# A change to a kernel

A Trainium2 kernel in Tile for eight cores. Each change is traced through the code before it is run; then its result is given, and at the end why.

## The inputs

From the reference program:

~~~python
D_MODEL = 1024
BATCH = 1
SEQ = 1024
DEPTH = 1
HEAD_DIM = 64
N_HEADS_DIL = 8
N_HEADS_FOX = 8
D_DIL = N_HEADS_DIL * HEAD_DIM
D_FOX = N_HEADS_FOX * HEAD_DIM
D_MIX = D_DIL + D_FOX
D_IN = 3 * D_DIL + 3 * D_FOX + N_HEADS_FOX
DILATED_BRANCHES = ((128, 1), (512, 4), (2048, 16))
SEG = 128
BLOCK_Q = 128
N_BUCKETS = 32
MAX_DISTANCE = 2048
N_GROUPS = 4
EXPERTS_PER_GROUP = 8
N_EXPERTS = N_GROUPS * EXPERTS_PER_GROUP
TOP_K_IN_GROUP = 2
D_EXPERT = 256
EPS = 1e-6
SCALE = HEAD_DIM ** -0.5
NEG_INF = -1e30
kernel_name = "hymba_dilated_fox_hmoe_layer"
_drawn_inputs = setup_float32
def setup_float32(seed: int = 0) -> dict:
    key = jax.random.key(0)
    ks = jax.random.split(key, 20)
    f32 = jnp.float32
    nrm = lambda k, shape, s: jax.random.normal(k, shape, f32) * s
    return {
        "x": nrm(ks[0], (BATCH, SEQ, D_MODEL), 1.0),
        "w_in": nrm(ks[1], (DEPTH, D_MODEL, D_IN), D_MODEL ** -0.5),
        "b_forget": 2.0 + nrm(ks[2], (DEPTH, N_HEADS_FOX), 0.5),
        "attn_norm": 1.0 + nrm(ks[3], (DEPTH, D_MODEL), 0.02),
        "out_norm_dil": 1.0 + nrm(ks[4], (DEPTH, D_DIL), 0.02),
        "out_norm_fox": 1.0 + nrm(ks[5], (DEPTH, D_FOX), 0.02),
        "w_out": nrm(ks[6], (DEPTH, D_MIX, D_MODEL), D_MIX ** -0.5),
        "ffn_norm": 1.0 + nrm(ks[7], (DEPTH, D_MODEL), 0.02),
        "w_router_group": nrm(ks[8], (DEPTH, D_MODEL, N_GROUPS), D_MODEL ** -0.5),
        "b_router_group": nrm(ks[9], (DEPTH, N_GROUPS), 0.01),
        "w_router_expert": nrm(ks[10], (DEPTH, D_MODEL, N_EXPERTS), D_MODEL ** -0.5),
        "b_router_expert": nrm(ks[11], (DEPTH, N_EXPERTS), 0.01),
        "w_expert_gate": nrm(ks[12], (DEPTH, N_EXPERTS, D_MODEL, D_EXPERT), D_MODEL ** -0.5),
        "w_expert_up": nrm(ks[13], (DEPTH, N_EXPERTS, D_MODEL, D_EXPERT), D_MODEL ** -0.5),
        "w_expert_down": nrm(ks[14], (DEPTH, N_EXPERTS, D_EXPERT, D_MODEL), D_EXPERT ** -0.5),
        "rel_bias": nrm(ks[15], (N_BUCKETS, N_HEADS_DIL), 0.5),
        "final_norm": 1.0 + nrm(ks[16], (D_MODEL,), 0.02),
    }
def setup_float32(seed=0):
    import zlib
    import numpy as np
    out = dict(_drawn_inputs(seed))
    spreads = {}
    factors = {'out_norm_dil': 3.134,
     'out_norm_fox': 3.173,
     'ffn_norm': 2.757,
     'b_router_group': 6.914,
     'b_router_expert': 4.002,
     'final_norm': 2.867}
    for name, (base, spread) in spreads.items():
        noise = np.random.default_rng([zlib.crc32(name.encode()), seed]).standard_normal(out[name].shape)
        drawn = base * np.exp(spread * noise) if base else spread * noise
        out[name] = __import__('jax').numpy.asarray(drawn.astype(out[name].dtype))
    for name, factor in factors.items():
        out[name] = (out[name] * factor).astype(out[name].dtype)
    return out
def setup_inputs():
    return {k: jnp.asarray(v).astype(jnp.bfloat16) for k, v in setup_float32(0).items()}
~~~

## The kernel

This version passes the check below. Parts that the changes do not touch are left out, as marked.

~~~python
import math
import numpy as np
import ml_dtypes
import concourse.bass as bass
from concourse import mybir
dt = mybir.dt
ALU = mybir.AluOpType
ACT = mybir.ActivationFunctionType
AX = mybir.AxisListType
BF, F16, F32, U32 = dt.bfloat16, dt.float16, dt.float32, dt.uint32
ALL = ("core_a", "core_b", "hbm")
GROUPS = [list(range(8))]
DBG = None
def input_shard_spec():
    return {
        "w_expert_gate": (None, ALL, None, None),
        "w_expert_up": (None, ALL, None, None),
        "w_expert_down": (None, ALL, None, None),
    }
def _bucket_tables():
    d = np.arange(-127, 1025)
    dc = np.maximum(d, 1).astype(np.float32)
    large = 16 + (np.log(dc / np.float32(16)) / np.float32(math.log(2048 / 16)) * np.float32(16)).astype(np.int32)
    bucket = np.where(d < 16, np.maximum(d, 0), np.minimum(large, 31))
    onehot = np.zeros((32, 1152), np.float32)
    onehot[bucket, np.arange(1152)] = 1.0
    onehot[:, d < 0] = 0.0
    cnt = ((d <= 128).astype(int) + ((d % 4 == 0) & (d <= 512)) + (d % 16 == 0)).astype(np.float64)
    logc = np.where((d >= 0) & (cnt > 0), np.log(np.maximum(cnt, 1)), -1e30).astype(np.float32)
    return onehot, logc[None, :]
def kernel(tc, ins, outs):
    nc = tc.nc
    pid = nc.partition_id()
    V, A, G, PE, SP = nc.vector, nc.scalar, nc.gpsimd, nc.tensor, nc.sync
    bf = ml_dtypes.bfloat16
    def dbg(name, ap):
        if DBG is not None and name in DBG:
            SP.dma_start(out=DBG[name], in_=ap)
# ... lines 39 to 43 left out
    iota_np = np.tile(np.arange(128, dtype=np.float32)[None, :], (128, 1))
# ... lines 45 to 57 left out
    with (
        tc.sbuf_pool(name="per", bufs=1) as per,
        tc.tile_pool(name="dram", bufs=1, space=bass.MemoryType.DRAM) as dram,
    ):
        def P(shape, dtype, name, bufs=1):
            return per.tile(shape, dtype, name=name, tag=name, bufs=bufs)
# ... lines 64 to 67 left out
        def T(shape, dtype, name, bufs=1):
            return a.tile(shape, dtype, name=name, tag=name, bufs=bufs)
# ... lines 70 to 73 left out
        def load_w(eng, i, k0=0, k1=8):
            eng.dma_start(
                out=wraw[:, k0:k1, i * 64 : (i + 1) * 64],
                in_=w_in[0, k0 * 128 : k1 * 128, bass.ds(pid * 64 + offs[i], 64)].rearrange("(k p) c -> p k c", p=128),
            )
        def load_xT(hf, k0, nk):
            SP.dma_start_transpose(
                out=xT[:, k0 : k0 + nk, hf * 512 : (hf + 1) * 512],
                in_=x_in[0, hf * 512 : (hf + 1) * 512, k0 * 128 : (k0 + nk) * 128],
            )
# ... lines 84 to 99 left out
        SP.dma_start(out=cbf[:], in_=cbf_d[:, :])
        load_xT(0, 6, 2)
        SP.dma_start(out=xo[:], in_=x_in[0, bass.ds(pid * 128, 128), :])
# ... lines 103 to 105 left out
        SP.dma_start(out=oh[:], in_=oh_d[:, :])
        SP.dma_start(out=lc[:], in_=lc_d[:, :])
# ... lines 108 to 113 left out
        SP.dma_start(out=ch[:], in_=ch_d[:, :])
        ident, striu, onesb, mN = (cbf[:, i * 128 : (i + 1) * 128] for i in range(4))
        identf, ntriuf, nonesf = (P([128, 128], F32, n) for n in ("identf", "ntriuf", "nonesf"))
        padrow = P([128, 1], F32, "padrow")
        iota, valsc, identh = ch[:, 0:128], ch[:, 128:224], ch[:, 224:352]
        QH, QL, KH, KL = (P([128, 1024], BF, n) for n in ("QH", "QL", "KH", "KL"))
        VR, VL = P([128, 8, 128], F16, "VR"), P([128, 8, 128], F16, "VL")
        W = P([128, 1024], F32, "W")
        NB = P([128, 1024], F32, "NB")
# ... lines 123 to 126 left out
        nhalf = P([128, 8], F32, "nhalf")
        G.memset(nhalf[:], -0.5)
        bv = dram.tile([1, 1152], F32, name="bv", tag="bv")
        Y = [dram.tile([1152, 512], BF, name=f"Y{c}", tag=f"Y{c}") for c in range(2)]
        H2 = dram.tile([1024, 1024], BF, name="H2", tag="H2")
        whi = T([128, 8, 385], BF, "whi")
        wlo = T([128, 8, 385], BF, "wlo")
        an = T([128, 8], F32, "an")
        V.tensor_copy(an[:], anb[:])
        def wprep(c0, c1, eng):
            for k in range(8):
                A.activation(out=whi[:, k, c0:c1], in_=wraw[:, k, c0:c1], func=ACT.Copy, scale=an[:, k : k + 1])
                eng.scalar_tensor_tensor(out=wlo[:, k, c0:c1], in0=wraw[:, k, c0:c1], scalar=an[:, k : k + 1], in1=whi[:, k, c0:c1], op0=ALU.mult, op1=ALU.subtract)
        rown = T([128, 2], F32, "rown")
        rrow = T([128, 128], F32, "rrow")
# ... lines 142 to 156 left out
        def acc():
            return pss.tile([128, 512], F32, name="s", tag="s")
        def bank(pool, name):
            return pool.tile([128, 512], F32, name=name, tag=name)
        def token_rstd():
# ... lines 162 to 169 left out
            with tc.collective(replica_groups=GROUPS, shared_outs=[rbc[:], rstd[:]], sems=2) as cc:
                i0 = cc.remote_dma_broadcast_einops(rbc[:], rrow[:], remote_sem=cc.sems[0], repeat="R p c -> S p R c")
                i1 = cc.remote_dma_broadcast_einops(rstd[:], rown[:, 1:2], remote_sem=cc.sems[1], repeat="R p c -> S p R c")
                cc.wait_inc(cc.sems[0], i0, acquire=[rbc[:]])
                cc.wait_inc(cc.sems[1], i1, acquire=[rstd[:]])
            V.scalar_tensor_tensor(out=ntriuf[:], in0=striu, scalar=-1.0, in1=ident, op0=ALU.mult, op1=ALU.subtract)
            G.memset(nonesf[:], -1.0)
        def qkproj(hf):
            sl = slice(hf * 512, (hf + 1) * 512)
            pp = [acc(), acc()]
            for k in range(8):
                for c in range(2):
                    for j, w in enumerate([whi, wlo]):
                        PE.matmul(pp[c][:], w[:, k, c * 128 : (c + 1) * 128], xT[:, k, sl], start=(k == 0 and j == 0), stop=(k == 7 and j == 1))
            return pp
        def qkout(hf, pp):
            sl = slice(hf * 512, (hf + 1) * 512)
            rb_ = rbc[:, hf * 4 : hf * 4 + 4].rearrange("p r c -> p (r c)")
            t32 = [T([128, 512], F32, f"t32{c}") for c in range(2)]
            for c in range(2):
                V.scalar_tensor_tensor(out=t32[c][:], in0=pp[c][:], scalar=0.125 if c == 0 else 1.0, in1=rb_, op0=ALU.mult, op1=ALU.mult)
            for c, H in enumerate([QH, KH]):
                A.copy(H[:, sl], t32[c][:])
            for c, (H, L) in enumerate([(QH, QL), (KH, KL)]):
                (V if hf == 0 else G).tensor_tensor(out=L[:, sl], in0=t32[c][:], in1=H[:, sl], op=ALU.subtract)
        def vproj(tp):
            ps = pspt.tile([128, 2, 256], F32, name="pt", tag="pt")
            for u in range(2):
                t = tp * 2 + u
                for k in range(8):
                    for j, w in enumerate([whi, wlo]):
                        PE.matmul(ps[:, u, 0:129], xT[:, k, t * 128 : (t + 1) * 128], w[:, k, 256:385], start=(k == 0 and j == 0), stop=(k == 7 and j == 1))
            return ps
        def vout(tp, ps):
            for u in range(2):
                t = tp * 2 + u
                A.activation(out=VR[:, t, :], in_=ps[:, u, 0:128], func=ACT.Copy, scale=rstd[:, t, 0:1])
                V.scalar_tensor_tensor(out=VL[:, t, :], in0=ps[:, u, 0:128], scalar=rstd[:, t, 0:1], in1=VR[:, t, :], op0=ALU.mult, op1=ALU.subtract)
            V.tensor_tensor(out=zf[:, tp * 2 : tp * 2 + 2], in0=ps[:, :, 128], in1=rstd[:, tp * 2 : tp * 2 + 2, 0], op=ALU.mult)
        def fgate(hf):
            sl = slice(hf * 4, hf * 4 + 4)
            z = zf[:, sl]
            V.tensor_scalar(out=z, in0=z, scalar1=bfo[:, 0:1], scalar2=None, op0=ALU.add)
            za = T([128, 4], F32, "za", bufs=2)
            V.scalar_tensor_tensor(out=za[:], in0=z, scalar=-1.0, in1=z, op0=ALU.mult, op1=ALU.max)
            yield
            A.activation(out=za[:], in_=za[:], func=ACT.Exp, scale=-1.0)
            A.activation(out=za[:], in_=za[:], func=ACT.Ln, bias=1.0)
            yield
            V.scalar_tensor_tensor(out=lf[:, sl], in0=z, scalar=0.0, in1=za[:], op0=ALU.min, op1=ALU.subtract)
            yield
            pr = acc()
            ts_ = osum(1)[:, 7, 0:4]
            PE.matmul(ts_, nonesf[:], lf[:, sl], start=True, stop=True)
            for tt in range(4):
                PE.matmul(pr[:, tt * 128 : (tt + 1) * 128], lf[:, hf * 4 + tt : hf * 4 + tt + 1].broadcast_to([128, 128]), ntriuf[:], start=True, stop=True)
            yield
            V.tensor_tensor_scan(out=inc[:, sl], data0=one4[:], data1=ts_, initial=0.0 if hf == 0 else inc[:, 3:4], op0=ALU.mult, op1=ALU.add)
            V.tensor_tensor(out=exc[:, sl], in0=inc[:, sl], in1=ts_, op=ALU.subtract)
            yield
            for tt in range(4):
                t = hf * 4 + tt
                A.activation(out=NB[:, t * 128 : (t + 1) * 128], in_=pr[:, tt * 128 : (tt + 1) * 128], func=ACT.Identity, bias=exc[:, t : t + 1])
            yield
        def biasvec():
            bvs = T([1, 1152], F32, "bvs")
            for c0 in range(0, 1152, 384):
                pb = bank(pso, "o")
                PE.matmul(pb[0:1, 0:384], rb[:], oh[:, c0 : c0 + 384], start=True, stop=True)
                V.tensor_tensor(out=bvs[:, c0 : c0 + 384], in0=pb[0:1, 0:384], in1=lc[:, c0 : c0 + 384], op=ALU.add)
            SP.dma_start(out=bv[:, :], in_=bvs[:])
            SP.dma_start(out=W[:], in_=bass.AP(bv.tensor, bv.offset, [[1, 128], [1, 1024]]))
        STEPS = [
            [(0, 0)], [(0, 1)], [(0, 2), (1, 0)], [(0, 7), (1, 1)], [(0, 6), (1, 2)],
            [(0, 5), (1, 7)], [(0, 4), (1, 6)], [(0, 3), (1, 5)], [(1, 4)], [(1, 3)],
        ]
        def osum(h):
            if h not in opsum:
                opsum[h] = pso.tile([128, 8, 64], F32, name="o", tag="o")
            return opsum[h]
        bank_of, t_of, p_of, pt_of, ps_of, opsum = {}, {}, {}, {}, {}, {}
        def chunk(I, ci):
            n = (I + 1) * 128
            return (ci * 512, min(512, n - ci * 512)) if ci * 512 < n else None
        def s_mm(k, ci):
            work = [(h, I, chunk(I, ci)) for h, I in STEPS[k] if chunk(I, ci)]
            for h, I, _ in work:
                bank_of[h, I, ci] = acc()
            for j, (q_, k_) in enumerate([(QH, KH), (QL, KH), (QH, KL)]):
                for h, I, (c0, w) in work:
                    r = slice(h * 64, h * 64 + 64)
                    last = h == 1 and c0 + w == (I + 1) * 128
                    PE.matmul(bank_of[h, I, ci][:, 0:w], q_[r, I * 128 : (I + 1) * 128], k_[r, c0 : c0 + w], start=(j == 0), stop=(j == 2 and not last))
            for h, I, (c0, w) in work:
                if h == 1 and c0 + w == (I + 1) * 128:
                    PE.matmul(bank_of[h, I, ci][:, w - 128 : w], ident, mN, start=False, stop=True)
        def s_max(k, ci):
            for h, I in STEPS[k]:
                if not chunk(I, ci):
                    continue
                c0, w = chunk(I, ci)
                if ci == 0:
                    t_of[h, I] = at.tile([128, 1024], F32, name=f"t{h}", tag=f"t{h}", bufs=2)
                xlo = I * 128 + 127 - (c0 + w - 1)
                b_ = W[:, xlo : xlo + w][:, ::-1] if h == 0 else NB[:, c0 : c0 + w]
                V.tensor_tensor_reduce(
                    out=t_of[h, I][:, c0 : c0 + w], in0=bank_of[h, I, ci][:, 0:w], in1=b_, scale=-1.0,
                    scalar=3e38 if ci == 0 else md[:, h, I, 0:1], op0=ALU.add, op1=ALU.min,
                    accum_out=md[:, h, I, ci : ci + 1],
                )
        def s_exp(k):
            for h, I in STEPS[k]:
                n, ci = (I + 1) * 128, 1 if I >= 4 else 0
                p = p_of[h, I] = at.tile([128, 1024], F16, name=f"p{h}", tag=f"p{h}", bufs=3)
                A.activation(out=p[:, 0:n], in_=t_of[h, I][:, 0:n], func=ACT.Exp, scale=-1.0, bias=md[:, h, I, ci : ci + 1], accum_out=den[:, h, I : I + 1])
        def p_tr(h, I):
            pt = pt_of[h, I] = pspt.tile([128, 8, 128], F16, name="pt", tag="pt")
            for J in range(I + 1):
                PE.transpose(pt[:, J, :], p_of[h, I][:, J * 128 : (J + 1) * 128], identh)
        def p_ev(h, I):
            ps = ps_of[h, I] = at.tile([128, 8, 128], F16, name="pts", tag="pts", bufs=3)
            (A.copy if h == 1 and I >= 5 else V.tensor_copy)(ps[:, 0 : I + 1], pt_of[h, I][:, 0 : I + 1])
        def p_pv(h, I):
            o = osum(h)
            for J in range(I + 1):
                for v_ in (VR, VL):
                    PE.matmul(o[:, I, :], ps_of[h, I][:, J, :], v_[:, J, h * 64 : (h + 1) * 64], start=(J == 0 and v_ is VR), stop=(J == I and v_ is VL))
        def p_norm(h, I):
            for sl in {2: [slice(0, 3)], 5: [slice(5, 8)], 3: [slice(3, 5)]}.get(I, []):
                V.reciprocal(out=rden[:, h, sl], in_=den[:, h, sl])
                V.tensor_tensor(out=osend[h][:, sl], in0=opsum[h][:, sl], in1=rden[:, h, sl].unsqueeze(2).broadcast_to([128, sl.stop - sl.start, 64]), op=ALU.mult)
        def step(k, between=lambda i: None):
            u = STEPS[k]
            nx = k + 2 if k + 2 < len(STEPS) else None
            p_tr(*u[0])
            if nx:
                s_mm(nx, 0)
            p_ev(*u[0])
            between(0)
            if len(u) > 1:
                p_tr(*u[1])
            if nx:
                s_max(nx, 0)
            p_pv(*u[0])
            if nx:
                s_mm(nx, 1)
            if len(u) > 1:
                p_ev(*u[1])
            p_norm(*u[0])
            between(1)
            if nx:
                s_max(nx, 1)
                s_exp(nx)
            if len(u) > 1:
                p_pv(*u[1])
                p_norm(*u[1])
            between(2)
        fz = T([128, 512], BF, "fz")
        V.memset(fz[:], 0.0)
        for _ in range(14):
            fl = acc()
            PE.matmul(fl[:], fz[:, 0:128], fz[:], start=True, stop=True)
        wprep(0, 256, V)
        pp0 = qkproj(0)
# ... lines 334 to 336 left out
        g2 = P([128, 2, 4], F32, "g2")
# ... lines 338 to 341 left out
        fgb = P([128, 1024], BF, "fgb")
        SP.dma_start(out=fgb[:], in_=ins["ffn_norm"][0:1, :].partition_broadcast(128))
        ngb = P([128, 1024], BF, "ngb")
        SP.dma_start(out=ngb[:], in_=ins["final_norm"][:].unsqueeze(0).partition_broadcast(128))
        brt = P([128, 36], BF, "brt")
        SP.dma_start(out=brt[:, 0:4], in_=ins["b_router_group"][0:1, :].partition_broadcast(128))
        SP.dma_start(out=brt[:, 4:36], in_=ins["b_router_expert"][0:1, :].partition_broadcast(128))
# ... lines 349 to 355 left out
        G.tensor_tensor(out=wrf[:], in0=wr[:], in1=fgc[:].unsqueeze(2).broadcast_to([128, 8, 36]), op=ALU.mult)
        zt = P([128, 1024], BF, "zt")
# ... lines 358 to 367 left out
        wo = at.tile([128, 8, 1024], BF, name="wo", tag="wo")
        G.tensor_copy(wo[0:1, 0, 0:1], KH[0:1, 0:1])
        SP.dma_start(out=wo[:], in_=ins["w_out"][0].rearrange("(k p) c -> p k c", p=128))
# ... lines 371 to 381 left out
        vout(1, v1)
        fg0, fg1 = fgate(0), None
        next(fg0)
        next(fg0)
        s_max(1, 0)
        s_exp(1)
        v2 = vproj(2)
        next(fg0)
        next(fg0)
        vout(2, v2)
        next(fg0)
        next(fg0)
        step(0)
        v3 = vproj(3)
        fg1 = fgate(1)
        step(1, lambda i: (vout(3, v3), next(fg1), next(fg1)) if i == 1 else None)
        next(fg1)
        step(2, lambda i: next(fg1) if i < 2 else next(fg1))
        pa.__exit__(None, None, None)
        pb_ = tc.sbuf_pool(name="pb", bufs=1, reuse_waits="tile")
        b = pb_.__enter__()
        def B(shape, dtype, name, bufs=1):
            return b.tile(shape, dtype, name=name, tag=name, bufs=bufs)
        coll = tc.collective(replica_groups=GROUPS, shared_outs=[orecv[0][:], orecv[1][:]], sems=2)
        cc = coll.__enter__()
        V.tensor_scalar(out=padrow[:], in0=valsc[:, 0:1], scalar1=1024.0, scalar2=None, op0=ALU.add)
        def send_o(h):
            inc_ = cc.remote_dma_broadcast_einops(orecv[h][:], osend[h][:], remote_sem=cc.sems[h], rearrange="R p S c -> S p R c")
            cc.wait_inc(cc.sems[h], inc_, acquire=[orecv[h][:]])
        for k in range(3, 10):
            step(k, lambda i: send_o(0) if i == 1 and k == 7 else send_o(1) if i == 2 and k == 9 else None)
        coll.__exit__(None, None, None)
        x1 = B([128, 1024], F32, "x1")
        x1a = B([128, 1024], F32, "x1a")
        ssq3 = B([128, 6], F32, "ssq3")
        rst3 = B([128, 4], F32, "rst3")
        OH = [B([128, 2, 4, 128], BF, f"OH{h}") for h in range(2)]
        pos = B([128, 32], F32, "pos")
        pos2 = B([128, 32, 2], F16, "pos2")
        vals = B([128, 8, 4, 3], F16, "vals")
        x1T = B([128, 8, 128], F32, "x1T")
        def m3():
            return bank(pso, "o")
        def tp3():
            return pspt.tile([128, 4, 128], F32, name="pt", tag="pt")
        if True:
            def osplit(h):
                tp = tp3()
                of_ = orecv[h][:].rearrange("p r c -> p (r c)")
                for k in range(4):
                    PE.transpose(tp[:, k, :], of_[:, k * 128 : (k + 1) * 128], identf[:])
                for k in range(4):
                    A.activation(out=OH[h][:, 0, k, :], in_=tp[:, k, :], func=ACT.Copy, scale=g2[:, h, k : k + 1])
                    V.scalar_tensor_tensor(out=OH[h][:, 1, k, :], in0=tp[:, k, :], scalar=g2[:, h, k : k + 1], in1=OH[h][:, 0, k, :], op0=ALU.mult, op1=ALU.subtract)
            def onorm(h):
                junk3 = B([128, 8, 64], BF, "junk3", bufs=2)
                A.activation(out=junk3[:], in_=orecv[h][:], func=ACT.Square, accum_out=ssq3[:, h : h + 1])
                G.tensor_scalar(out=ssq3[:, h : h + 1], in0=ssq3[:, h : h + 1], scalar1=1.0 / 512, scalar2=eps_c, op0=ALU.mult, op1=ALU.add)
                G.tensor_tensor(out=rst3[:, h : h + 1], in0=ssq3[:, h : h + 1], in1=nhalf[:, 0:1], op=ALU.pow)
            def oproj(h, c, j):
                for k in range(4):
                    PE.matmul(yps[h][c][:], OH[h][:, j, k, :], wo[:, h * 4 + k, c * 512 : (c + 1) * 512], start=(j == 0 and k == 0), stop=(j == 1 and k == 3))
            def resid(c):
                cs = slice(c * 512, (c + 1) * 512)
                V.scalar_tensor_tensor(out=x1a[:, cs], in0=yps[0][c][:], scalar=rst3[:, 0:1], in1=xo[:, cs], op0=ALU.mult, op1=ALU.add)
            for c in range(2):
                SP.dma_start(out=Y[c][:, :].rearrange("(b p) c -> p b c", p=128), in_=zt[:, 0:512].unsqueeze(1).broadcast_to([128, 9, 512]))
            yps = [[acc(), acc()], [acc(), acc()]]
            osplit(0)
            onorm(0)
# ... lines 452 to 462 left out
            for c in range(2):
                cs = slice(c * 512, (c + 1) * 512)
                V.scalar_tensor_tensor(out=x1[:, cs], in0=yps[1][c][:], scalar=rst3[:, 1:2], in1=x1a[:, cs], op0=ALU.mult, op1=ALU.add)
                junk4 = B([128, 512], BF, "junk4", bufs=2)
                tp = tp3()
                for k in range(4):
                    PE.transpose(tp[:, k, :], x1[:, (c * 4 + k) * 128 : (c * 4 + k + 1) * 128], identf[:])
                if c == 0:
                    oproj(1, 1, 1)
                A.activation(out=junk4[:], in_=x1[:, cs], func=ACT.Square, accum_out=ssq3[:, 2 + c : 3 + c])
                A.copy(x1T[:, c * 4 : c * 4 + 4], tp[:])
                if c == 0:
                    G.tensor_scalar(out=ssq3[:, 4:5], in0=ssq3[:, 2:3], scalar1=1.0 / 1024, scalar2=eps_c, op0=ALU.mult, op1=ALU.add)
            manual.__exit__(None, None, None)
            dbg("x1", x1[:])
            V.scalar_tensor_tensor(out=ssq3[:, 5:6], in0=ssq3[:, 3:4], scalar=1.0 / 1024, in1=ssq3[:, 4:5], op0=ALU.mult, op1=ALU.add)
            G.tensor_tensor(out=rst3[:, 2:3], in0=ssq3[:, 5:6], in1=nhalf[:, 0:1], op=ALU.pow)
            u1 = B([128, 512], F32, "u1")
            V.tensor_tensor(out=u1[:], in0=x1[:, 512:1024], in1=fgb[:, 512:1024], op=ALU.mult)
            h2 = [B([128, 512], BF, f"h2{c}") for c in range(2)]
            msk = B([128, 8, 4], BF, "msk")
            cwl = B([128, 8, 4], F32, "cwl")
            coll = tc.collective(replica_groups=GROUPS, shared_outs=[H2[:, :], msk[:], cwl[:]], sems=4)
            cc = coll.__enter__()
            pl = m3()
            for k in range(8):
                PE.matmul(pl[:, 0:36], x1T[:, k, :], wrf[:, k, :], start=(k == 0), stop=(k == 7))
            lg = B([128, 36], F32, "lg")
            V.scalar_tensor_tensor(out=lg[:], in0=pl[:, 0:36], scalar=rst3[:, 2:3], in1=brt[:], op0=ALU.mult, op1=ALU.add)
            V.scalar_tensor_tensor(out=h2[0][:], in0=x1[:, 0:512], scalar=rst3[:, 2:3], in1=fgb[:, 0:512], op0=ALU.mult, op1=ALU.mult)
            A.activation(out=h2[1][:], in_=u1[:], func=ACT.Copy, scale=rst3[:, 2:3])
            inca = cc.remote_dma_broadcast_einops(H2[:, 0:512], h2[0][:], remote_sem=cc.sems[0], repeat="R p c -> S (R p) c")
            dbg("lg", lg[:])
            sc = B([128, 16], F32, "sc")
            V.reduce_max(out=sc[:, 0:1], in_=lg[:, 0:4], axis=AX.X)
            V.tensor_scalar(out=sc[:, 1:2], in0=sc[:, 0:1], scalar1=-1.0, scalar2=None, op0=ALU.mult)
            ge = B([128, 4], F32, "ge")
            A.activation(out=ge[:], in_=lg[:, 0:4], func=ACT.Exp, bias=sc[:, 1:2], accum_out=sc[:, 2:3])
            pen = B([128, 4], F32, "pen")
            V.tensor_scalar(out=pen[:], in0=lg[:, 0:4], scalar1=sc[:, 0:1], scalar2=-1e30, op0=ALU.is_lt, op1=ALU.mult)
            sel = B([128, 4, 8], F32, "sel")
            V.tensor_tensor(out=sel[:], in0=lg[:, 4:36].rearrange("p (g e) -> p g e", g=4), in1=pen[:].unsqueeze(2).broadcast_to([128, 4, 8]), op=ALU.add)
            selv = sel[:].rearrange("p g e -> p (g e)")
            top = B([128, 8], F32, "top")
            V.max(out=top[:], in_=selv)
            smask = B([128, 32], BF, "smask")
            V.tensor_scalar(out=smask[:], in0=selv, scalar1=top[:, 1:2], scalar2=None, op0=ALU.is_ge)
            incm = cc.remote_dma_broadcast_einops(msk[:], smask[:], remote_sem=cc.sems[3], rearrange="R t (S e) -> S t R e")
            cc.wait_inc(cc.sems[3], incm, acquire=[msk[:]])
            V.tensor_scalar(out=sc[:, 3:4], in0=top[:, 0:1], scalar1=-1.0, scalar2=None, op0=ALU.mult)
            ee = B([128, 32], F32, "ee")
            A.activation(out=ee[:], in_=selv, func=ACT.Exp, bias=sc[:, 3:4])
            warm = B([128, 1], F32, "warm")
            A.activation(out=warm[:], in_=ee[:, 0:1], func=ACT.Silu)
            cw = B([128, 32], F32, "cw")
            V.scalar_tensor_tensor(out=cw[:], in0=selv, scalar=top[:, 1:2], in1=ee[:], op0=ALU.is_ge, op1=ALU.mult, accum_out=sc[:, 4:5])
            V.tensor_tensor(out=sc[:, 5:6], in0=sc[:, 4:5], in1=sc[:, 2:3], op=ALU.mult)
            V.reciprocal(out=sc[:, 6:7], in_=sc[:, 5:6])
            V.tensor_scalar(out=cw[:], in0=cw[:], scalar1=sc[:, 6:7], scalar2=None, op0=ALU.mult)
            dbg("cw", cw[:])
            incc = cc.remote_dma_broadcast_einops(cwl[:], cw[:], remote_sem=cc.sems[2], rearrange="R t (S e) -> S t R e")
            incb = cc.remote_dma_broadcast_einops(H2[:, 512:1024], h2[1][:], remote_sem=cc.sems[1], repeat="R p c -> S (R p) c")
            cc.wait_inc(cc.sems[2], incc, acquire=[cwl[:]])
            cc.wait_inc(cc.sems[0], inca, acquire=[H2[:, 0:512]])
            cc.wait_inc(cc.sems[1], incb, acquire=[H2[:, 512:1024]])
            coll.__exit__(None, None, None)
            G.tensor_copy(vals[:].rearrange("p t e v -> p (t e v)"), valsc)
            pp = m3()
            mflat = msk[:].rearrange("p t e -> p (t e)")
            PE.matmul(pp[:, 0:32], striu, mflat, start=True, stop=False)
            for t in range(7):
                PE.matmul(
                    pp[:, 4 * (t + 1) : 32].rearrange("p (t e) -> p t e", e=4), onesb,
                    msk[:, t, :].unsqueeze(1).broadcast_to([128, 7 - t, 4]), start=False, stop=(t == 6),
                )
            V.scalar_tensor_tensor(out=pos[:], in0=mflat, scalar=-2048.0, in1=pp[:, 0:32], op0=ALU.mult, op1=ALU.add)
            V.tensor_scalar(
                out=pos2[:].rearrange("p (e t) b -> p t e b", e=4), in0=pos[:].rearrange("p (t e) -> p t e", e=4).unsqueeze(3).broadcast_to([128, 8, 4, 2]),
# ... lines 541 to 545 left out
        patt.__exit__(None, None, None)
        pc_ = tc.sbuf_pool(name="pc", bufs=1, reuse_waits="tile")
        b = pc_.__enter__()
        with (
            tc.psum_pool(name="pid", bufs=1) as pidp,
            tc.psum_pool(name="ptx", bufs=2) as ptx,
            tc.psum_pool(name="pgu", bufs=2) as pgu,
            tc.psum_pool(name="pyd", bufs=3) as pyd,
        ):
            idv = B([128, 4, 3], F32, "idv")
            ib = B([128, 4], F32, "ib")
            gi = [B([128, 1], U32, f"gi{e}") for e in range(4)]
            si = [B([128, 1], U32, f"si{e}") for e in range(4)]
            xg = [None] * 4
            for e in range(4):
                oneh = B([128, 8, 128], F16, "oneh", bufs=2)
                V.tensor_tensor(
                    out=oneh[:].rearrange("p t (a b) -> p t a b", b=2),
                    in0=iota.rearrange("p (a b) -> p a b", b=2).unsqueeze(1).broadcast_to([128, 8, 64, 2]),
                    in1=pos2[:, e * 8 : e * 8 + 8].unsqueeze(2).broadcast_to([128, 8, 64, 2]), op=ALU.is_equal,
                )
                pi = pidp.tile([128, 512], F32, name="pi", tag="pi")
                for t in range(8):
                    PE.matmul(pi[:, 0:3], oneh[:, t, :], vals[:, t, e, :], start=(t == 0), stop=(t == 7))
                V.tensor_copy(gi[e][:], pi[:, 0:1])
                V.tensor_copy(idv[:, e, :], pi[:, 0:3])
                xg[e] = B([128, 1024], BF, f"xg{e}")
                G.indirect_dma_start(out=xg[e][:], out_offset=None, in_=H2[:, :], in_offset=bass.IndirectOffsetOnAxis(ap=gi[e][:, 0:1], axis=0))
            for _ in range(7):
                fl = pyd.tile([128, 512], F32, name="yp", tag="yp")
                PE.matmul(fl[:], oneh[:, 0, :], oneh[:, 0:4, :], start=True, stop=True)
            V.tensor_scalar(out=ib[:], in0=idv[:, :, 1], scalar1=-1.0, scalar2=1.0, op0=ALU.mult, op1=ALU.add)
            V.scalar_tensor_tensor(out=ib[:], in0=ib[:], scalar=padrow[:, 0:1], in1=idv[:, :, 0], op0=ALU.mult, op1=ALU.add)
            for e in range(4):
                V.tensor_copy(si[e][:], ib[:, e : e + 1])
            def xpose(e):
                tp = ptx.tile([128, 8, 128], BF, name="tpx", tag="tpx")
                for k in range(8):
                    PE.transpose(tp[:, k, :], xg[e][:, k * 128 : (k + 1) * 128], ident)
                xgT = B([128, 8, 128], BF, "xgT", bufs=2)
                V.tensor_copy(xgT[:, 0:5], tp[:, 0:5])
                A.copy(xgT[:, 5:8], tp[:, 5:8])
                return xgT
            def gateup(e, xgT):
                pg = pgu.tile([128, 4, 128], F32, name="pg", tag="pg")
                sg = B([128, 2, 128], F32, "sg", bufs=2)
                he = B([128, 2, 128], BF, "he", bufs=2)
                for c in range(2):
                    for q, wt in ((0, wg), (1, wu)):
                        for k in range(8):
                            PE.matmul(pg[:, q * 2 + c, :], wt[:, e, k, c * 128 : (c + 1) * 128], xgT[:, k, :], start=(k == 0), stop=(k == 7))
                    A.activation(out=sg[:, c], in_=pg[:, c, :], func=ACT.Silu)
                    V.tensor_tensor(out=he[:, c], in0=sg[:, c], in1=pg[:, 2 + c, :], op=ALU.mult)
                return he
            def down(e, he):
                for c in range(2):
                    yp = pyd.tile([128, 512], F32, name="yp", tag="yp")
                    for k in range(2):
                        PE.matmul(yp[:], he[:, k, :], wd[:, e, k, c * 512 : (c + 1) * 512], start=(k == 0), stop=(k == 1))
                    ys = B([128, 512], BF, f"ys{c}", bufs=2)
                    if c == 0:
                        A.activation(out=ys[:], in_=yp[:], func=ACT.Copy, scale=idv[:, e, 2:3])
                    else:
                        V.tensor_scalar(out=ys[:], in0=yp[:], scalar1=idv[:, e, 2:3], scalar2=None, op0=ALU.mult)
                    G.indirect_dma_start(
                        out=Y[c][:, :], out_offset=bass.IndirectOffsetOnAxis(ap=si[e][:, 0:1], axis=0), in_=ys[:], in_offset=None,
                        compute_op=ALU.add, oob_is_err=True,
                    )
                return ys
            hprev = None
            for e in range(4):
# ... lines 617 to 620 left out
                hprev = he
            lasty = down(3, hprev)
            for _ in range(18):
                fl = pyd.tile([128, 512], F32, name="yp", tag="yp")
                PE.matmul(fl[:], lasty[:, 0:128], lasty[:], start=True, stop=True)
        NQ, QW = 4, 256
        yr = [B([128, 8, QW], BF, f"yr{c}") for c in range(NQ)]
        every = [B([128, 8, QW], BF, f"every{c}") for c in range(NQ)]
        rall = B([128, 8, 1], F32, "rall")
        x2 = B([128, 1024], F32, "x2")
        ssq5 = B([128, 8], F32, "ssq5")
        r5 = B([128, 1], F32, "r5")
        with (
            tc.collective(replica_groups=GROUPS, shared_outs=[t_[:] for t_ in yr + every] + [rall[:]], sems=2 * NQ + 1) as cc,
            tc.psum_pool(name="pz", bufs=1) as pz,
        ):
            for c in range(NQ):
                y0 = (c % 2) * QW
                i_ = cc.remote_dma_broadcast_einops(yr[c][:], Y[c // 2][0:1024, y0 : y0 + QW], remote_sem=cc.sems[c], rearrange="R (S p) c -> S p R c")
                cc.wait_inc(cc.sems[c], i_, acquire=[yr[c][:]])
            def ag(c):
                i_ = cc.remote_dma_broadcast_einops(every[c][:], of[c][:], remote_sem=cc.sems[NQ + c], repeat="R p c -> S p R c")
                cc.wait_inc(cc.sems[NQ + c], i_, acquire=[every[c][:]])
            of = [B([128, QW], BF, f"of{c}") for c in range(NQ)]
            for c in range(NQ):
                cs = slice(c * QW, (c + 1) * QW)
                zp = pz.tile([128, 512], F32, name=f"zp{c}", tag=f"zp{c}")
                for R in range(8):
                    PE.matmul(zp[:, 0:QW], ident, yr[c][:, R, :], start=(R == 0), stop=(R == 7))
                V.tensor_tensor(out=x2[:, cs], in0=zp[:, 0:QW], in1=x1[:, cs], op=ALU.add)
                V.tensor_tensor(out=of[c][:], in0=x2[:, cs], in1=ngb[:, cs], op=ALU.mult)
# ... lines 652 to 660 left out
            ir = cc.remote_dma_broadcast_einops(rall[:], r5[:], remote_sem=cc.sems[2 * NQ], repeat="R p f -> S p R f")
            cc.wait_inc(cc.sems[2 * NQ], ir, acquire=[rall[:]])
            ag(NQ - 1)
            ov = outs[0][0].rearrange("(r p) c -> p r c", p=128)
# ... lines 665 to 674 left out
~~~

## The check

Each version is built for the chip and then run in the instruction-level simulator with its race detector on. The run must end, and the outputs must be finite and agree with the reference within bounds. A version can fail by a data race, a semaphore race, a deadlock, NaN or inf, wrong values, a read of memory that it has not written, or a refusal by the build. The simulator fills memory that was never written with NaN and refuses most reads of bytes that still belong to an earlier tile. Tile gives a tile its slot at its first write; tiles of one tag take their slots in the order in which the code first writes them, while other ready work may be reordered; a deadlock over slots is found when the kernel is built.

## Change 1, to the kernel above

~~~diff
--- before.py
+++ after.py
@@ -127,8 +127,8 @@
         nhalf = P([128, 8], F32, "nhalf")
         G.memset(nhalf[:], -0.5)
         bv = dram.tile([1, 1152], F32, name="bv", tag="bv")
-        Y = [dram.tile([1152, 512], BF, name=f"Y{c}", tag=f"Y{c}") for c in range(2)]
-        H2 = dram.tile([1024, 1024], BF, name="H2", tag="H2")
+        Y = dram.tile([1152, 1024], BF, name="Y", tag="Y")
+        H2 = dram.tile([1024, 1026], BF, name="H2", tag="H2")
         whi = T([128, 8, 385], BF, "whi")
         wlo = T([128, 8, 385], BF, "wlo")
         an = T([128, 8], F32, "an")
@@ -204,6 +204,8 @@
             for u in range(2):
                 t = tp * 2 + u
                 A.activation(out=VR[:, t, :], in_=ps[:, u, 0:128], func=ACT.Copy, scale=rstd[:, t, 0:1])
+            for u in range(2):
+                t = tp * 2 + u
                 V.scalar_tensor_tensor(out=VL[:, t, :], in0=ps[:, u, 0:128], scalar=rstd[:, t, 0:1], in1=VR[:, t, :], op0=ALU.mult, op1=ALU.subtract)
             V.tensor_tensor(out=zf[:, tp * 2 : tp * 2 + 2], in0=ps[:, :, 128], in1=rstd[:, tp * 2 : tp * 2 + 2, 0], op=ALU.mult)
         def fgate(hf):
@@ -240,8 +242,8 @@
             SP.dma_start(out=bv[:, :], in_=bvs[:])
             SP.dma_start(out=W[:], in_=bass.AP(bv.tensor, bv.offset, [[1, 128], [1, 1024]]))
         STEPS = [
-            [(0, 0)], [(0, 1)], [(0, 2), (1, 0)], [(0, 7), (1, 1)], [(0, 6), (1, 2)],
-            [(0, 5), (1, 7)], [(0, 4), (1, 6)], [(0, 3), (1, 5)], [(1, 4)], [(1, 3)],
+            [(0, 0)], [(0, 1)], [(0, 2), (1, 0)], [(0, 7), (1, 1), (1, 2)],
+            [(0, 6), (1, 7)], [(0, 5), (1, 6)], [(0, 4), (1, 5)], [(0, 3), (1, 4)], [(1, 3)],
         ]
         def osum(h):
             if h not in opsum:
@@ -306,23 +308,25 @@
                 s_mm(nx, 0)
             p_ev(*u[0])
             between(0)
+            if nx:
+                s_max(nx, 0)
             if len(u) > 1:
                 p_tr(*u[1])
-            if nx:
-                s_max(nx, 0)
-            p_pv(*u[0])
+                p_ev(*u[1])
             if nx:
                 s_mm(nx, 1)
-            if len(u) > 1:
-                p_ev(*u[1])
+            p_pv(*u[0])
             p_norm(*u[0])
             between(1)
             if nx:
                 s_max(nx, 1)
                 s_exp(nx)
-            if len(u) > 1:
-                p_pv(*u[1])
-                p_norm(*u[1])
+            for w in u[2:]:
+                p_tr(*w)
+                p_ev(*w)
+            for w in u[1:]:
+                p_pv(*w)
+                p_norm(*w)
             between(2)
         fz = T([128, 512], BF, "fz")
         V.memset(fz[:], 0.0)
@@ -391,12 +395,16 @@
         vout(2, v2)
         next(fg0)
         next(fg0)
-        step(0)
         v3 = vproj(3)
         fg1 = fgate(1)
-        step(1, lambda i: (vout(3, v3), next(fg1), next(fg1)) if i == 1 else None)
+        step(0)
+        vout(3, v3)
         next(fg1)
-        step(2, lambda i: next(fg1) if i < 2 else next(fg1))
+        next(fg1)
+        step(1, lambda i: next(fg1) if i == 0 else next(fg1) if i == 1 else None)
+        next(fg1)
+        next(fg1)
+        step(2)
         pa.__exit__(None, None, None)
         pb_ = tc.sbuf_pool(name="pb", bufs=1, reuse_waits="tile")
         b = pb_.__enter__()
@@ -408,14 +416,14 @@
         def send_o(h):
             inc_ = cc.remote_dma_broadcast_einops(orecv[h][:], osend[h][:], remote_sem=cc.sems[h], rearrange="R p S c -> S p R c")
             cc.wait_inc(cc.sems[h], inc_, acquire=[orecv[h][:]])
-        for k in range(3, 10):
-            step(k, lambda i: send_o(0) if i == 1 and k == 7 else send_o(1) if i == 2 and k == 9 else None)
+        for k in range(3, 9):
+            step(k, lambda i: send_o(0) if i == 1 and k == 7 else send_o(1) if i == 2 and k == 8 else None)
         coll.__exit__(None, None, None)
         x1 = B([128, 1024], F32, "x1")
         x1a = B([128, 1024], F32, "x1a")
         ssq3 = B([128, 6], F32, "ssq3")
         rst3 = B([128, 4], F32, "rst3")
-        OH = [B([128, 2, 4, 128], BF, f"OH{h}") for h in range(2)]
+        OH = [[B([128, 4, 128], BF, f"OH{h}{j}") for j in range(2)] for h in range(2)]
         pos = B([128, 32], F32, "pos")
         pos2 = B([128, 32, 2], F16, "pos2")
         vals = B([128, 8, 4, 3], F16, "vals")
@@ -426,13 +434,15 @@
             return pspt.tile([128, 4, 128], F32, name="pt", tag="pt")
         if True:
             def osplit(h):
-                tp = tp3()
                 of_ = orecv[h][:].rearrange("p r c -> p (r c)")
-                for k in range(4):
-                    PE.transpose(tp[:, k, :], of_[:, k * 128 : (k + 1) * 128], identf[:])
-                for k in range(4):
-                    A.activation(out=OH[h][:, 0, k, :], in_=tp[:, k, :], func=ACT.Copy, scale=g2[:, h, k : k + 1])
-                    V.scalar_tensor_tensor(out=OH[h][:, 1, k, :], in0=tp[:, k, :], scalar=g2[:, h, k : k + 1], in1=OH[h][:, 0, k, :], op0=ALU.mult, op1=ALU.subtract)
+                for kk in range(0, 4, 2):
+                    tp = tp3()
+                    for k in range(kk, kk + 2):
+                        PE.transpose(tp[:, k, :], of_[:, k * 128 : (k + 1) * 128], identf[:])
+                    for k in range(kk, kk + 2):
+                        A.activation(out=OH[h][0][:, k, :], in_=tp[:, k, :], func=ACT.Copy, scale=g2[:, h, k : k + 1])
+                    for k in range(kk, kk + 2):
+                        V.scalar_tensor_tensor(out=OH[h][1][:, k, :], in0=tp[:, k, :], scalar=g2[:, h, k : k + 1], in1=OH[h][0][:, k, :], op0=ALU.mult, op1=ALU.subtract)
             def onorm(h):
                 junk3 = B([128, 8, 64], BF, "junk3", bufs=2)
                 A.activation(out=junk3[:], in_=orecv[h][:], func=ACT.Square, accum_out=ssq3[:, h : h + 1])
@@ -440,12 +450,17 @@
                 G.tensor_tensor(out=rst3[:, h : h + 1], in0=ssq3[:, h : h + 1], in1=nhalf[:, 0:1], op=ALU.pow)
             def oproj(h, c, j):
                 for k in range(4):
-                    PE.matmul(yps[h][c][:], OH[h][:, j, k, :], wo[:, h * 4 + k, c * 512 : (c + 1) * 512], start=(j == 0 and k == 0), stop=(j == 1 and k == 3))
+                    PE.matmul(yps[h][c][:], OH[h][j][:, k, :], wo[:, h * 4 + k, c * 512 : (c + 1) * 512], start=(j == 0 and k == 0), stop=(j == 1 and k == 3))
             def resid(c):
                 cs = slice(c * 512, (c + 1) * 512)
                 V.scalar_tensor_tensor(out=x1a[:, cs], in0=yps[0][c][:], scalar=rst3[:, 0:1], in1=xo[:, cs], op0=ALU.mult, op1=ALU.add)
-            for c in range(2):
-                SP.dma_start(out=Y[c][:, :].rearrange("(b p) c -> p b c", p=128), in_=zt[:, 0:512].unsqueeze(1).broadcast_to([128, 9, 512]))
+            SP.dma_start(out=Y[:, :].rearrange("(b p) c -> p b c", p=128), in_=zt[:].unsqueeze(1).broadcast_to([128, 9, 1024]))
+            h2 = [B([128, 512], BF, f"h2{c}") for c in range(2)]
+            msk = B([128, 8, 4], BF, "msk")
+            cwl = B([128, 8, 4], F32, "cwl")
+            coll = tc.collective(replica_groups=GROUPS, shared_outs=[H2[:, :], msk[:], cwl[:]], sems=5)
+            cc = coll.__enter__()
+            inch = []
             yps = [[acc(), acc()], [acc(), acc()]]
             osplit(0)
             onorm(0)
@@ -463,6 +478,8 @@
             for c in range(2):
                 cs = slice(c * 512, (c + 1) * 512)
                 V.scalar_tensor_tensor(out=x1[:, cs], in0=yps[1][c][:], scalar=rst3[:, 1:2], in1=x1a[:, cs], op0=ALU.mult, op1=ALU.add)
+                V.tensor_tensor(out=h2[c][:], in0=x1[:, cs], in1=fgb[:, cs], op=ALU.mult)
+                inch.append(cc.remote_dma_broadcast_einops(H2[:, cs], h2[c][:], remote_sem=cc.sems[c], repeat="R p c -> S (R p) c"))
                 junk4 = B([128, 512], BF, "junk4", bufs=2)
                 tp = tp3()
                 for k in range(4):
@@ -477,21 +494,15 @@
             dbg("x1", x1[:])
             V.scalar_tensor_tensor(out=ssq3[:, 5:6], in0=ssq3[:, 3:4], scalar=1.0 / 1024, in1=ssq3[:, 4:5], op0=ALU.mult, op1=ALU.add)
             G.tensor_tensor(out=rst3[:, 2:3], in0=ssq3[:, 5:6], in1=nhalf[:, 0:1], op=ALU.pow)
-            u1 = B([128, 512], F32, "u1")
-            V.tensor_tensor(out=u1[:], in0=x1[:, 512:1024], in1=fgb[:, 512:1024], op=ALU.mult)
-            h2 = [B([128, 512], BF, f"h2{c}") for c in range(2)]
-            msk = B([128, 8, 4], BF, "msk")
-            cwl = B([128, 8, 4], F32, "cwl")
-            coll = tc.collective(replica_groups=GROUPS, shared_outs=[H2[:, :], msk[:], cwl[:]], sems=4)
-            cc = coll.__enter__()
+            r3hl = B([128, 2], BF, "r3hl")
+            G.tensor_copy(r3hl[:, 0:1], rst3[:, 2:3])
+            G.tensor_tensor(out=r3hl[:, 1:2], in0=rst3[:, 2:3], in1=r3hl[:, 0:1], op=ALU.subtract)
+            incr = cc.remote_dma_broadcast_einops(H2[:, 1024:1026], r3hl[:], remote_sem=cc.sems[4], repeat="R p c -> S (R p) c")
             pl = m3()
             for k in range(8):
                 PE.matmul(pl[:, 0:36], x1T[:, k, :], wrf[:, k, :], start=(k == 0), stop=(k == 7))
             lg = B([128, 36], F32, "lg")
             V.scalar_tensor_tensor(out=lg[:], in0=pl[:, 0:36], scalar=rst3[:, 2:3], in1=brt[:], op0=ALU.mult, op1=ALU.add)
-            V.scalar_tensor_tensor(out=h2[0][:], in0=x1[:, 0:512], scalar=rst3[:, 2:3], in1=fgb[:, 0:512], op0=ALU.mult, op1=ALU.mult)
-            A.activation(out=h2[1][:], in_=u1[:], func=ACT.Copy, scale=rst3[:, 2:3])
-            inca = cc.remote_dma_broadcast_einops(H2[:, 0:512], h2[0][:], remote_sem=cc.sems[0], repeat="R p c -> S (R p) c")
             dbg("lg", lg[:])
             sc = B([128, 16], F32, "sc")
             V.reduce_max(out=sc[:, 0:1], in_=lg[:, 0:4], axis=AX.X)
@@ -508,7 +519,6 @@
             smask = B([128, 32], BF, "smask")
             V.tensor_scalar(out=smask[:], in0=selv, scalar1=top[:, 1:2], scalar2=None, op0=ALU.is_ge)
             incm = cc.remote_dma_broadcast_einops(msk[:], smask[:], remote_sem=cc.sems[3], rearrange="R t (S e) -> S t R e")
-            cc.wait_inc(cc.sems[3], incm, acquire=[msk[:]])
             V.tensor_scalar(out=sc[:, 3:4], in0=top[:, 0:1], scalar1=-1.0, scalar2=None, op0=ALU.mult)
             ee = B([128, 32], F32, "ee")
             A.activation(out=ee[:], in_=selv, func=ACT.Exp, bias=sc[:, 3:4])
@@ -521,10 +531,11 @@
             V.tensor_scalar(out=cw[:], in0=cw[:], scalar1=sc[:, 6:7], scalar2=None, op0=ALU.mult)
             dbg("cw", cw[:])
             incc = cc.remote_dma_broadcast_einops(cwl[:], cw[:], remote_sem=cc.sems[2], rearrange="R t (S e) -> S t R e")
-            incb = cc.remote_dma_broadcast_einops(H2[:, 512:1024], h2[1][:], remote_sem=cc.sems[1], repeat="R p c -> S (R p) c")
+            cc.wait_inc(cc.sems[0], inch[0], acquire=[H2[:, 0:512]])
+            cc.wait_inc(cc.sems[1], inch[1], acquire=[H2[:, 512:1024]])
+            cc.wait_inc(cc.sems[4], incr, acquire=[H2[:, 1024:1026]])
+            cc.wait_inc(cc.sems[3], incm, acquire=[msk[:]])
             cc.wait_inc(cc.sems[2], incc, acquire=[cwl[:]])
-            cc.wait_inc(cc.sems[0], inca, acquire=[H2[:, 0:512]])
-            cc.wait_inc(cc.sems[1], incb, acquire=[H2[:, 512:1024]])
             coll.__exit__(None, None, None)
             G.tensor_copy(vals[:].rearrange("p t e v -> p (t e v)"), valsc)
             pp = m3()
@@ -554,11 +565,12 @@
         ):
             idv = B([128, 4, 3], F32, "idv")
             ib = B([128, 4], F32, "ib")
+            xr = B([128, 4], F32, "xr")
             gi = [B([128, 1], U32, f"gi{e}") for e in range(4)]
             si = [B([128, 1], U32, f"si{e}") for e in range(4)]
-            xg = [None] * 4
+            xg, ohs = [None] * 4, [None] * 4
             for e in range(4):
-                oneh = B([128, 8, 128], F16, "oneh", bufs=2)
+                oneh = ohs[e] = B([128, 8, 128], F16, f"oneh{e}")
                 V.tensor_tensor(
                     out=oneh[:].rearrange("p t (a b) -> p t a b", b=2),
                     in0=iota.rearrange("p (a b) -> p a b", b=2).unsqueeze(1).broadcast_to([128, 8, 64, 2]),
@@ -566,11 +578,15 @@
                 )
                 pi = pidp.tile([128, 512], F32, name="pi", tag="pi")
                 for t in range(8):
-                    PE.matmul(pi[:, 0:3], oneh[:, t, :], vals[:, t, e, :], start=(t == 0), stop=(t == 7))
+                    PE.matmul(pi[:, 0:1], oneh[:, t, :], valsc.rearrange("p (t e v) -> p t e v", t=8, e=4)[:, t, e, 0:1], start=(t == 0), stop=(t == 7))
                 V.tensor_copy(gi[e][:], pi[:, 0:1])
-                V.tensor_copy(idv[:, e, :], pi[:, 0:3])
-                xg[e] = B([128, 1024], BF, f"xg{e}")
+                xg[e] = B([128, 1026], BF, f"xg{e}")
                 G.indirect_dma_start(out=xg[e][:], out_offset=None, in_=H2[:, :], in_offset=bass.IndirectOffsetOnAxis(ap=gi[e][:, 0:1], axis=0))
+            pi = pidp.tile([128, 512], F32, name="pi", tag="pi")
+            for e in range(4):
+                for t in range(8):
+                    PE.matmul(pi[:, e * 3 : e * 3 + 3], ohs[e][:, t, :], vals[:, t, e, :], start=(t == 0), stop=(t == 7))
+            V.tensor_copy(idv[:].rearrange("p e v -> p (e v)"), pi[:, 0:12])
             for _ in range(7):
                 fl = pyd.tile([128, 512], F32, name="yp", tag="yp")
                 PE.matmul(fl[:], oneh[:, 0, :], oneh[:, 0:4, :], start=True, stop=True)
@@ -579,6 +595,8 @@
             for e in range(4):
                 V.tensor_copy(si[e][:], ib[:, e : e + 1])
             def xpose(e):
+                V.tensor_tensor(out=xr[:, e : e + 1], in0=xg[e][:, 1024:1025], in1=xg[e][:, 1025:1026], op=ALU.add)
+                V.tensor_scalar(out=xg[e][:, 0:1024], in0=xg[e][:, 0:1024], scalar1=xr[:, e : e + 1], scalar2=None, op0=ALU.mult)
                 tp = ptx.tile([128, 8, 128], BF, name="tpx", tag="tpx")
                 for k in range(8):
                     PE.transpose(tp[:, k, :], xg[e][:, k * 128 : (k + 1) * 128], ident)
@@ -598,19 +616,19 @@
                     V.tensor_tensor(out=he[:, c], in0=sg[:, c], in1=pg[:, 2 + c, :], op=ALU.mult)
                 return he
             def down(e, he):
+                ys = B([128, 1024], BF, "ys", bufs=2)
                 for c in range(2):
                     yp = pyd.tile([128, 512], F32, name="yp", tag="yp")
                     for k in range(2):
                         PE.matmul(yp[:], he[:, k, :], wd[:, e, k, c * 512 : (c + 1) * 512], start=(k == 0), stop=(k == 1))
-                    ys = B([128, 512], BF, f"ys{c}", bufs=2)
                     if c == 0:
-                        A.activation(out=ys[:], in_=yp[:], func=ACT.Copy, scale=idv[:, e, 2:3])
+                        A.activation(out=ys[:, 0:512], in_=yp[:], func=ACT.Copy, scale=idv[:, e, 2:3])
                     else:
-                        V.tensor_scalar(out=ys[:], in0=yp[:], scalar1=idv[:, e, 2:3], scalar2=None, op0=ALU.mult)
-                    G.indirect_dma_start(
-                        out=Y[c][:, :], out_offset=bass.IndirectOffsetOnAxis(ap=si[e][:, 0:1], axis=0), in_=ys[:], in_offset=None,
-                        compute_op=ALU.add, oob_is_err=True,
-                    )
+                        V.tensor_scalar(out=ys[:, 512:1024], in0=yp[:], scalar1=idv[:, e, 2:3], scalar2=None, op0=ALU.mult)
+                G.indirect_dma_start(
+                    out=Y[:, :], out_offset=bass.IndirectOffsetOnAxis(ap=si[e][:, 0:1], axis=0), in_=ys[:], in_offset=None,
+                    compute_op=ALU.add, oob_is_err=True,
+                )
                 return ys
             hprev = None
             for e in range(4):
@@ -622,7 +640,7 @@
             lasty = down(3, hprev)
             for _ in range(18):
                 fl = pyd.tile([128, 512], F32, name="yp", tag="yp")
-                PE.matmul(fl[:], lasty[:, 0:128], lasty[:], start=True, stop=True)
+                PE.matmul(fl[:], lasty[:, 0:128], lasty[:, 0:512], start=True, stop=True)
         NQ, QW = 4, 256
         yr = [B([128, 8, QW], BF, f"yr{c}") for c in range(NQ)]
         every = [B([128, 8, QW], BF, f"every{c}") for c in range(NQ)]
@@ -635,8 +653,8 @@
             tc.psum_pool(name="pz", bufs=1) as pz,
         ):
             for c in range(NQ):
-                y0 = (c % 2) * QW
-                i_ = cc.remote_dma_broadcast_einops(yr[c][:], Y[c // 2][0:1024, y0 : y0 + QW], remote_sem=cc.sems[c], rearrange="R (S p) c -> S p R c")
+                y0 = c * QW
+                i_ = cc.remote_dma_broadcast_einops(yr[c][:], Y[0:1024, y0 : y0 + QW], remote_sem=cc.sems[c], rearrange="R (S p) c -> S p R c")
                 cc.wait_inc(cc.sems[c], i_, acquire=[yr[c][:]])
             def ag(c):
                 i_ = cc.remote_dma_broadcast_einops(every[c][:], of[c][:], remote_sem=cc.sems[NQ + c], repeat="R p c -> S p R c")
~~~

### Trace

1. Hunks in order.
 - DRAM: `Y` becomes one [1152, 1024] tile and `H2` becomes [1024, 1026].
 - `vout`: both `VR` writes now precede both `VL` writes; one "pt" bank.
 - `STEPS`: nine entries, entry 3 with three units.
 - `step`: new order and a loop over `u[2:]`; tags "s", "pt", "pts", `t1`, `p1`.
 - Driver: `vproj(3)` before `step(0)`; the `fg1` calls are respaced.
 - `range(3, 9)`, with `send_o(1)` at k == 8.
 - `OH` is split into four tiles; `osplit` uses two "pt" tiles; `oproj` is reindexed.
 - Zero fill of `Y` from all of `zt`; the collective opens early with five semaphores.
 - `h2` is sent unscaled; `r3hl` is sent into columns 1024:1026; the waits move to the end.
 - Dispatch: `oneh{e}`, index from `valsc`, `idv` in one later bank, `xg` 1026 wide, `xr` scaling in `xpose`.
 - `down`: one `ys` and one scatter. The final read uses `y0 = c * QW`.

2. `fgate` trips. The generator has six yields: after `za`, after Ln, after `lf`, after the matmuls, after the scan, after `NB`. The new driver calls `next(fg1)` twice after `vout(3, v3)`, twice in `step(1)` and twice after it: six, so no StopIteration. `vout(3, v3)` writes `zf[:, 6:8]` before the first call.
 Is `NB[:, 512:1024]` written before use? Its first reader is (1, 7) in `STEPS[4]`, whose `s_max` runs in `step(2)`. `step(1)` reads only (1, 1) and (1, 2), columns 0:384, from `fg0`. It closes on the two calls before `step(2)`.

3. Does `ts_ = osum(1)[:, 7, 0:4]` destroy head 1 sums? The Trainium skill's PSUM page says a first matmul clears the written bits of the whole bank. `fg1` writes it in `step(1)`, and the first `p_pv(1, 0)` is in `step(2)`. No head 1 group is open then. The scan and the subtraction that read `ts_` are also emitted before `step(2)`.

4. Score banks. `yps = [[acc(), acc()], [acc(), acc()]]` makes four "s" tiles in the passing code; the tag likely has at least four slots.
 In `step(1)`, nx = 3: `s_mm(3, 0)` takes three tiles, for (0, 7), (1, 1), (1, 2); `s_max(3, 0)` reads them; `s_mm(3, 1)` takes one for (0, 7). Then `pr = acc()` in `between(1)` is a fifth: it needs the first slot, whose reader is emitted already.
 In `step(2)`, `s_mm(4, 0)` takes two and `s_mm(4, 1)` two, after the `NB` reads of `pr`. The three open groups lie in three banks. No slot waits on a later line.

5. Probability slots, where the three-unit step is the risk. Tag `p1` has bufs=3 and is written in the order (1,0), (1,1), (1,2), (1,7), (1,6), (1,5).
 `step(0)` writes the first; `step(1)` writes the second and third.
 The fourth, `s_exp(4)` in `step(2)`, reuses the slot of (1,0), read by `p_tr(*u[1])` earlier in the same step.
 The fifth, `s_exp(5)` in `step(3)`, needs the slot of (1,1). `p_tr(*u[1])` for (1,1) precedes it; (1,2), transposed only afterwards, sits in another slot.
 The sixth, in `step(4)`, takes the slot of (1,2), finished in `step(3)`.
 `p0` has one tile per step. `t1`, bufs=2, holds (1,1) and (1,2) together and both are read by `s_exp(3)` before the next write. "pts", bufs=3, holds at most three.

6. "pt" slots. `v3` stays live across `step(0)`, which has one `p_tr`. The old code kept `v3` live across the `p_tr` of `step(1)`, so two slots exist. In every step each `p_tr` is followed by its `p_ev` before the next `p_tr`.

7. Normalisation. Each head's order is 0, 1, 2, 7, 6, 5, 4, 3. The trigger I=2 finds 0..2, I=5 finds 5..7, I=3 finds 3..4. (0,3) is unit 0 of step 7, normalised before `between(1)`, where `send_o(0)` runs. (1,3) is the lone unit of step 8, normalised before `between(2)`, where `send_o(1)` runs. `STEPS` holds entries 0..8, so `range(3, 9)` covers the rest.

8. `osplit`: at kk=0 the tile is written and read at k=0,1; at kk=2 the second at k=2,3. No unwritten part is read. All four slices of `OH[h][0]` and `OH[h][1]` are written, and `oproj` reads `OH[h][j][:, k, :]`, as the old layout did. Other callers there are left out; the call signatures are unchanged.

9. Zero fill. `zt[:]` is now read over 1024 columns where 0:512 was read before. Who writes 512:1024? `zt = P([128, 1024], BF, "zt")` is printed, but its memset is among lines left out, so this stays open; the allocation is full width.
 The shapes agree: 9 × 128 = 1152 rows.

10. Collective and semaphores. Sems 0 and 1 carry `H2` halves, 4 carries the scale columns, 3 `msk`, 2 `cwl`: five, each with one increment and one wait. All five sends are emitted before the five waits, so no core waits ahead of a send that a peer needs. The acquires cover 0:512, 512:1024 and 1024:1026, all of the 1026 columns the gather reads. The prior collective is exited first. `manual` is entered on a line left out, and the new collective now opens before its exit; the printed lines show no fault from that.
 `h2[c]` is written before each send and never rewritten.

11. Scale. `r3hl` is high part plus remainder in bf16, made by GpSimd from SBUF only. The gather brings both beside the row, and `xr` is their fp32 sum. `xg * xr` in place covers columns 0:1024 with identical input and output patterns. The VectorE page allows an fp32 [P, 1] scalar with bf16 data. The result is the old normalised row with one further bf16 rounding; the router still uses fp32 `x1T` and `rst3`, so selections do not move. An empty slot gathers row 0, finite.

12. Dispatch. Is `valsc` legal as moving operand beside fp16 `oneh`? `valsc`, `iota` and `identh` are slices of the one `ch`, and `identh` already serves fp16 transposes. Its 96 columns are 8 × 4 × 3, and `vals` is copied from it; lines left out that fill the weight do not show element 0 changing. Token ids up to 1023 are exact in fp16.
 The late `pi` bank runs four groups one after another in columns 0:3, 3:6, 6:9, 9:12. A new start clears bits but keeps data, and nothing resumes an older group. Tag "pi" has one slot; each tile's reader precedes the next write. `ohs[e]` has its own tag, so all four survive: 4 KiB more.

13. `down`: `ys` is filled by ScalarE in 0:512 and VectorE in 512:1024 before the scatter. Pad rows stay at 1024 + p, so destinations are unique. The DMA page warns that accumulating DMAs on the same bytes lose additions unless the earlier one is waited for; here all four name the one tile `Y`, whose dependencies Tile tracks. The final read at 0, 256, 512, 768 matches the old column mapping, and the filler reads `lasty[:, 0:512]`, written.

14. Forecast: a pass. The riskiest new access is the fifth `p1` write in `step(3)`, closed by `p_tr(*u[1])` ahead of `s_exp(nx)`. What remains open are the unseen memset of `zt` and the unseen `manual` context; neither printed line points to a failure.

Verdict before the run: it passes the check (chance of passing: 80 in 100).

### Result

The version passed the check.

## Why change 1 passed

A near version produced NaN or inf:

~~~text
concourse.bass_interp.WorkerFailure: Worker process crashed during simulation: 3 (exit code 1), 6 (exit code 1)
Worker 3 raised bass_rust.NonfiniteError: rst3_1067 has 1 nan elements, 0.390625%
(The other workers' errors are in this exception's `raised`, and on stderr.)
~~~

From that version to this one:

~~~diff
--- before.py
+++ after.py
@@ -495,5 +495,8 @@
             V.scalar_tensor_tensor(out=ssq3[:, 5:6], in0=ssq3[:, 3:4], scalar=1.0 / 1024, in1=ssq3[:, 4:5], op0=ALU.mult, op1=ALU.add)
             G.tensor_tensor(out=rst3[:, 2:3], in0=ssq3[:, 5:6], in1=nhalf[:, 0:1], op=ALU.pow)
-            incr = cc.remote_dma_broadcast_einops(H2[:, 1024:1026], rst3[:, 2:3].bitcast(BF), remote_sem=cc.sems[4], repeat="R p c -> S (R p) c")
+            r3hl = B([128, 2], BF, "r3hl")
+            G.tensor_copy(r3hl[:, 0:1], rst3[:, 2:3])
+            G.tensor_tensor(out=r3hl[:, 1:2], in0=rst3[:, 2:3], in1=r3hl[:, 0:1], op=ALU.subtract)
+            incr = cc.remote_dma_broadcast_einops(H2[:, 1024:1026], r3hl[:], remote_sem=cc.sems[4], repeat="R p c -> S (R p) c")
             pl = m3()
             for k in range(8):
@@ -563,4 +566,5 @@
             idv = B([128, 4, 3], F32, "idv")
             ib = B([128, 4], F32, "ib")
+            xr = B([128, 4], F32, "xr")
             gi = [B([128, 1], U32, f"gi{e}") for e in range(4)]
             si = [B([128, 1], U32, f"si{e}") for e in range(4)]
@@ -592,5 +596,6 @@
                 V.tensor_copy(si[e][:], ib[:, e : e + 1])
             def xpose(e):
-                V.tensor_scalar(out=xg[e][:, 0:1024], in0=xg[e][:, 0:1024], scalar1=xg[e][:, 1024:1026].bitcast(F32), scalar2=None, op0=ALU.mult)
+                V.tensor_tensor(out=xr[:, e : e + 1], in0=xg[e][:, 1024:1025], in1=xg[e][:, 1025:1026], op=ALU.add)
+                V.tensor_scalar(out=xg[e][:, 0:1024], in0=xg[e][:, 0:1024], scalar1=xr[:, e : e + 1], scalar2=None, op0=ALU.mult)
                 tp = ptx.tile([128, 8, 128], BF, name="tpx", tag="tpx")
                 for k in range(8):
~~~

The likeliest place to break was the per-token scale that now travels beside the unscaled row in `H2[:, 1024:1026]`. `rst3` is fp32 and `H2` is bf16. The near version sent `rst3[:, 2:3].bitcast(BF)`, so the low 16 bits of each fp32 went out as a bf16 number. When the eight bits in its exponent field are all ones and its seven fraction bits are not all zero, that number is NaN, although the fp32 value is finite.

The message fits: `rst3_1067 has 1 nan elements, 0.390625%` is 1 of 256. The bf16 view holds 128 × 2 = 256 elements; all of `rst3`, [128, 4], would be 512.

The passing version keeps it right with `G.tensor_copy(r3hl[:, 0:1], rst3[:, 2:3])` and the subtraction into `r3hl[:, 1:2]`. Both words are then real, finite bf16 numbers, the rounded value and its remainder. `xr` adds them in fp32 before `xg` is scaled.

The rule, that a read is checked for NaN in the dtype of its view, comes from the message. Whether a plain byte copy of such a word would do harm on the chip is not run.

The trace in hindsight. The forecast was right. Step 11 decided it: it followed `r3hl` to `xr`, but did not ask why the fp32 bits were not sent as they are.

Step 5 is false in "`p0` has one tile per step": `STEPS[8]` is `[(1, 3)]` and writes none. Its `p1` list stops at (1,5), while (1,4) and (1,3) follow; their slots are freed by earlier transposes as well.

Step 10 gives a false reason in "so no core waits ahead of a send": the order of the lines is not what frees the sends, because `wait_inc` here only declares a coming count and holds no engine; this core's later accesses to the acquired buffers wait.

Steps 8, 9, 10 and 12 rested partly on left-out lines. The pass settles, for the simulator, the doubts about `zt` and `manual`.

To carry over. When an fp32 value is carried through a bf16 buffer by a bitcast, check whether its low half can read as NaN in the dtype of the view; a rounded value plus its remainder stays finite when the value is an ordinary finite scale.
